# Transformer layers with forgetting, dilated and gated linear attention, plus feed-forward

A Trainium2 kernel in Tile, and a series of changes to it. Each change is traced through the code, then its result is given.

The kernel runs 256 tokens of width 2048 through two layers, and every large weight matrix streams from HBM as `[P, 4, 512]` tiles through the three slots of tag `raw`. The Scalar engine copies each half tile into an F32R high part and the Vector engine subtracts it to get a low part, so `mm3` forms each product from three matmuls. `gemm` accumulates the two 128-row halves of the tokens in two PSUM tiles, and between units `pump` steps Python generators that emit norms, attention, convolution and gated linear attention. Most SBUF activations rotate through 33 slots that `alloc` and `free` hand out by index. The generators' `yield` points and the `ready` tests fix the order in which instructions are emitted, and Tile derives the semaphores from the reads and writes of each tile.

## The inputs

The reference program's inputs, by name, type and shape:

~~~text
x: float32 [1, 256, 2048]
positions: int32 [1, 256]
mix_norm: float32 [1, 2048]
ffn_norm: float32 [1, 2048]
fox_w_in: float32 [1, 2048, 6160]
fox_b_f: float32 [1, 16]
fox_q_gain: float32 [1, 128]
fox_k_gain: float32 [1, 128]
fox_w_out: float32 [1, 2048, 2048]
mla_w_in: float32 [0, 2048, 1088]
mla_q_a_gain: float32 [0, 512]
mla_kv_a_gain: float32 [0, 512]
mla_w_q_b: float32 [0, 512, 3072]
mla_w_kv_b: float32 [0, 512, 4096]
mla_q_gain: float32 [0, 192]
mla_k_gain: float32 [0, 192]
mla_w_out: float32 [0, 2048, 2048]
sb_w_in: float32 [0, 2048, 6144]
sb_q_gain: float32 [0, 128]
sb_k_gain: float32 [0, 128]
sb_w_out: float32 [0, 2048, 2048]
sgu_w_in: float32 [0, 2048, 4096]
sgu_v_gain: float32 [0, 2048]
sgu_w_s: float32 [0, 16, 128, 128]
sgu_b_s: float32 [0, 16, 128]
sgu_w_out: float32 [0, 2048, 2048]
ffn_w_up: float32 [1, 2048, 11264]
ffn_conv_w: float32 [1, 3, 11264]
ffn_conv_b: float32 [1, 11264]
ffn_w_down: float32 [1, 5632, 2048]
norm1_g_2: float32 [1, 2048]
w_in_2: float32 [1, 2048, 6160]
gla_gate_w2_2: float32 [1, 16, 512]
gla_gate_b_2: float32 [1, 512]
gla_onorm_g_2: float32 [1, 256]
q_norm_g_2: float32 [1, 128]
k_norm_g_2: float32 [1, 128]
rel_bias_2: float32 [32, 8]
w_out_2: float32 [1, 2048, 2048]
norm2_g_2: float32 [1, 2048]
w_gate_2: float32 [1, 2048, 5632]
w_up_2: float32 [1, 2048, 5632]
w_down_2: float32 [1, 5632, 2048]
~~~

## The kernel

This version passes the check below.

~~~python
from collections import deque
from contextlib import ExitStack
import numpy as np
import concourse.bass as bass
import concourse.tile as tile
from concourse import mybir
from concourse._compat import with_exitstack
F32 = mybir.dt.float32
F32R = mybir.dt.float32r
BF16 = mybir.dt.bfloat16
I32 = mybir.dt.int32
AF = mybir.ActivationFunctionType
ALU = mybir.AluOpType
AX = mybir.AxisListType
P = 128
D = 2048
S = 256
KG = D // 512
DFF = 5632
JF = DFF // 512
EPS = 1e-6
NEG = -1e30
BIG = 3.0e38
C_MIX, C_FFN, C_N1, C_N2 = 0, 16, 32, 48
C_QG, C_KG, C_Q2, C_K2 = 64, 65, 66, 67
C_ON, C_GB, C_CB, C_CW, C_BF = 68, 70, 74, 162, 426
NCOLS = 442
K_LNC, K_TRI, K_ONE, K_ID, K_GM, K_SEL = 0, 256, 384, 512, 640, 768
NCONST = 784
NSLOT = 33
NRAW = 3
NSPL = 5
LEAD = 4
WARM = 2
PE_CONV = 8
@with_exitstack
def fox_gla_dilated_kernel(
    ctx: ExitStack,
    tc: tile.TileContext,
    x: bass.AP,
    x_t: bass.AP,
    cols_d: bass.AP,
    const_d: bass.AP,
    gate_w2: bass.AP,
    rel_d: bass.AP,
    w_n: bass.AP,
    w1: bass.AP,
    w2: bass.AP,
    w3: bass.AP,
    w4: bass.AP,
    w5: bass.AP,
    w6: bass.AP,
    w7g: bass.AP,
    w7u: bass.AP,
    w8: bass.AP,
    out: bass.AP,
):
    nc = tc.nc
    pe, act, dve, pool = nc.tensor, nc.scalar, nc.vector, nc.gpsimd
    cpool = ctx.enter_context(tc.tile_pool(name="const", bufs=1))
    rawp = ctx.enter_context(tc.tile_pool(name="raw", bufs=NRAW))
    splp = ctx.enter_context(tc.tile_pool(name="spl", bufs=NSPL))
    slots = ctx.enter_context(tc.tile_pool(name="slots", bufs=1))
    small = ctx.enter_context(tc.tile_pool(name="small", bufs=2))
    accp = ctx.enter_context(tc.tile_pool(name="acc", bufs=4, space=bass.MemoryType.PSUM))
    sidep = ctx.enter_context(tc.tile_pool(name="side", bufs=4, space=bass.MemoryType.PSUM))
    dramp = ctx.enter_context(tc.tile_pool(name="scratch", bufs=1, space=bass.MemoryType.DRAM))
    free_slots = deque(range(NSLOT))
    slot_of = {}
    def alloc(shape, dt, name):
        i = free_slots.popleft()
        t = slots.tile([P] + shape, dt, tag=f"s{i}", name=name)
        slot_of[id(t)] = (i, t)
        return t
    def free(*ts):
        for t in ts:
            i, _ = slot_of.pop(id(t))
            free_slots.append(i)
    cols = cpool.tile([P, NCOLS], F32, name="cols")
    const = cpool.tile([P, NCONST], F32, name="const")
    mhalf = cpool.tile([P, 16], F32, name="mhalf")
    ident = const[:, K_ID:K_ID + P]
    def side(shape, name):
        return sidep.tile([P] + shape, F32, tag="b", name=name)
    def col(c, n=1):
        return cols[:, c:c + n]
    def hi_of(out_, in_, scale=None):
        if scale is None:
            act.copy(out_, in_)
        else:
            act.activation(out=out_, in_=in_, func=AF.Copy, scale=scale)
    def lo_of(out_, in_, hi, scale=None):
        if scale is None:
            dve.tensor_tensor(out=out_, in0=in_, in1=hi.bitcast(F32), op=ALU.subtract)
        else:
            dve.scalar_tensor_tensor(
                out=out_, in0=in_, scalar=scale, in1=hi.bitcast(F32), op0=ALU.mult, op1=ALU.subtract
            )
    def mm3(out_, xh, xl, wh, wl, first, last):
        pe.matmul(out_, xh, wh, start=first, stop=False)
        pe.matmul(out_, xh, wl, start=False, stop=False)
        pe.matmul(out_, xl, wh, start=False, stop=last)
    x_tiles = []
    plan = []
    raw_t = {}
    spl_t = {}
    def prep_x(kg, kts=range(4)):
        for kt in kts:
            d = x_tiles[kg * 2 + kt // 2][:, kt % 2]
            g_ = col(C_MIX + kg * 4 + kt)
            hi_of(d[:, 0], xr[kg][:, kt], g_)
            lo_of(d[:, 1], xr[kg][:, kt], d[:, 0], g_)
            if kt == 3:
                pool.tensor_tensor(out=xr[kg], in0=xr[kg], in1=xr[kg], op=ALU.mult)
                if kg:
                    pool.tensor_tensor(out=xr[0], in0=xr[0], in1=xr[kg], op=ALU.add)
                    free(xr[kg])
    next_dma = [0]
    next_spl = [0]
    def dma_to(i):
        while next_dma[0] <= min(i, len(plan) - 1):
            k = next_dma[0]
            t = rawp.tile([P, 4, 512], F32, tag="raw", name="raw")
            src = plan[k].rearrange("p (k c) -> p k c", c=512)
            if k == 0:
                for q in range(4):
                    load_x(0, q)
                    nc.sync.dma_start(out=t[:, q], in_=src[:, q])
            else:
                if k < KG:
                    load_x(k)
                if k < 3:
                    for q in (slice(0, 2), slice(2, 4)):
                        nc.sync.dma_start(out=t[:, q], in_=src[:, q])
                else:
                    nc.sync.dma_start(out=t, in_=src)
                if k == 5:
                    nc.sync.dma_start(out=const, in_=const_d)
                    nc.sync.dma_start(out=wn, in_=w_n.rearrange("p (a k c) -> p a k c", a=2, c=16))
                if 16 <= k < 20:
                    c = k - 16
                    h[c] = alloc([2, 512], F32, f"h{c}")
                    nc.sync.dma_start(out=h[c], in_=x[:, c * 512:(c + 1) * 512].rearrange("(t p) c -> p t c", p=P))
            raw_t[k] = t
            next_dma[0] += 1
    def split_to(u, mid=None):
        while next_spl[0] <= min(u, 2 * len(plan) - 1):
            k = next_spl[0]
            dma_to(k // 2 + NRAW - 1)
            if k in (2, 4, 6):
                prep_x(k // 2)
            r = raw_t[k // 2][:, (k % 2) * 2:(k % 2) * 2 + 2]
            wh = splp.tile([P, 2, 512], F32R, tag="wh", name="wh")
            wl = splp.tile([P, 2, 512], F32R, tag="wl", name="wl")
            if k == 0:
                for q in range(2):
                    if q:
                        mid()
                    hi_of(wh[:, q], r[:, q])
                    lo_of(wl[:, q], r[:, q], wh[:, q])
            else:
                hi_of(wh, r)
                lo_of(wl, r, wh)
            spl_t[k] = (wh, wl)
            if k % 2:
                raw_t.pop(k // 2)
            next_spl[0] += 1
    fast = []
    slow = deque()
    rate = [1]
    def step(g):
        try:
            next(g)
            return True
        except StopIteration:
            return False
    def pump():
        for g in list(fast):
            if not step(g):
                fast.remove(g)
        for _ in range(rate[0]):
            while slow and not step(slow[0]):
                slow.popleft()
    def start_fast(g):
        if step(g):
            fast.append(g)
    unit = [0]
    def gemm(xt, kgs, evac, ready=None, last=False):
        acc = [accp.tile([P, 512], F32, tag="a", name=f"acc{t}") for t in range(2)]
        n = 0
        tot = 4 * len(kgs)
        for kg in kgs:
            while ready is not None and not ready(kg):
                pump()
            for half in range(2):
                u = unit[0]
                unit[0] += 1
                split_to(u + LEAD)
                wh, wl = spl_t.pop(u)
                xx = xt[kg * 2 + half]
                for t in range(2):
                    sl = slice(t * P, (t + 1) * P)
                    for kk in range(2):
                        mm3(acc[t], xx[:, kk, 0, sl], xx[:, kk, 1, sl], wh[:, kk], wl[:, kk],
                            n + kk == 0, n + kk == tot - 1)
                n += 2
                if last:
                    free(xx)
                if n == tot:
                    start_fast(evac(acc))
                else:
                    pump()
    def rstd(ms, n, dim, name):
        r = small.tile([P, n], F32, tag="rs" + name, name="rs" + name)
        pool.tensor_scalar(out=r, in0=ms, scalar1=1.0 / dim, scalar2=EPS, op0=ALU.mult, op1=ALU.add)
        pool.tensor_tensor(out=r, in0=r, in1=mhalf[:, 0:n], op=ALU.pow)
        return r
    def sumsq(ss, cb, h):
        for t in range(2):
            j = small.tile([P, 512], BF16, tag="junk", name="junk", bufs=1)
            act.activation(out=j, in_=h[:, t], func=AF.Square, accum_out=ss[:, t, cb:cb + 1])
    def row_rstd(ss, name):
        ms = small.tile([P, 2], F32, tag="ms" + name, name="ms" + name)
        dve.tensor_reduce(out=ms, in_=ss, axis=AX.X, op=ALU.add)
        return rstd(ms, 2, D, name)
    h = {}
    xr = [alloc([4, S], F32, f"xr{i}") for i in range(KG)]
    wn = cpool.tile([P, 2, 16, 16], F32, name="wn")
    gqk = cpool.tile([P, 2], F32, name="gqk")
    def load_x(i, kt=None):
        src = x_t[i].rearrange("p (k c) -> p k c", c=S)
        if kt is None:
            nc.sync.dma_start(out=xr[i], in_=src)
        else:
            nc.sync.dma_start(out=xr[i][:, kt], in_=src[:, kt])
    rows = {}
    def new_t(n, name):
        return [alloc([2, 2, S], F32R, f"{name}{i}") for i in range(n)]
    def transposes(src, dst, gains):
        for half in range(2):
            ps = side([2, S], "tp")
            d = dst[half]
            for kk in range(2):
                kt = half * 2 + kk
                for t in range(2):
                    pe.transpose(ps[:, kk, t * P:(t + 1) * P], src[:, t, kt * P:(kt + 1) * P], ident)
            if gains is None:
                hi_of(d[:, :, 0], ps)
                lo_of(d[:, :, 1], ps, d[:, :, 0])
            else:
                for kk in range(2):
                    kt = half * 2 + kk
                    hi_of(d[:, kk, 0], ps[:, kk], gains(kt))
                    lo_of(d[:, kk, 1], ps[:, kk], d[:, kk, 0], gains(kt))
    def flip(src, dst):
        sv = src.rearrange("p t (k q c) -> p t k q c", q=4, c=32)
        dv = dst.rearrange("p k (t r) -> p t k r", t=2)
        for i in range(4):
            for j in range(4):
                dve.transpose(out=dv[32 * j:32 * j + 32, :, :, 32 * i:32 * i + 32], in_=sv[32 * i:32 * i + 32, :, :, j])
                if j % 2:
                    yield
    def split_flipped(y, dst, gains):
        for half in range(2):
            d = dst[half]
            if gains is None:
                sl = slice(half * 2, half * 2 + 2)
                hi_of(d[:, :, 0], y[:, sl])
                lo_of(d[:, :, 1], y[:, sl], d[:, :, 0])
            else:
                for kk in range(2):
                    kt = half * 2 + kk
                    hi_of(d[:, kk, 0], y[:, kt], gains(kt))
                    lo_of(d[:, kk, 1], y[:, kt], d[:, kk, 0], gains(kt))
    def resid(cb, ss, tt, gcol, rname, done):
        def evac(acc):
            for t in range(2):
                dve.tensor_tensor(out=h[cb][:, t], in0=acc[t], in1=h[cb][:, t], op=ALU.add)
            gains = lambda kt: col(gcol + cb * 4 + kt)
            yield
            if cb < KG - 1:
                sumsq(ss, cb, h[cb])
                y = alloc([4, S], F32, "flip")
                yield from flip(h[cb], y)
                d = new_t(2, rname)
                split_flipped(y, d, gains)
                free(y)
                tt.extend(d)
                done.add(cb)
            else:
                while len(tt) < 2 * cb:
                    yield
                tt.extend(new_t(2, rname))
                transposes(h[cb], tt[cb * 2:cb * 2 + 2], gains)
                done.add(cb)
                sumsq(ss, cb, h[cb])
            if cb == KG - 1:
                rows[rname] = row_rstd(ss, rname)
        return evac
    def logsig(z, n, shape):
        def tl(name):
            return small.tile([P] + shape, F32, tag="ls" + name + str(n), name="ls" + name, bufs=1)
        e, u, l = tl("e"), tl("u"), tl("l")
        act.activation(out=e, in_=z, func=AF.Abs)
        act.activation(out=e, in_=e, func=AF.Exp, scale=-1.0)
        yield
        dve.tensor_scalar(out=u, in0=e, scalar1=1.0, scalar2=None, op0=ALU.add)
        act.activation(out=l, in_=u, func=AF.Ln)
        yield
        dve.scalar_tensor_tensor(out=u, in0=u, scalar=-1.0, in1=e, op0=ALU.add, op1=ALU.subtract)
        dve.tensor_tensor(out=l, in0=l, in1=u, op=ALU.subtract)
        dve.scalar_tensor_tensor(out=z, in0=z, scalar=0.0, in1=l, op0=ALU.min, op1=ALU.subtract)
    def head_norm(q):
        sq = alloc([2, 512], F32, "sq")
        act.activation(out=sq, in_=q, func=AF.Square)
        ms = small.tile([P, 8], F32, tag="hms", name="hms")
        dve.tensor_reduce(out=ms, in_=sq.rearrange("p t (n d) -> p (t n) d", d=P), axis=AX.X, op=ALU.add)
        free(sq)
        r = rstd(ms, 8, P, "h")
        qv = q.rearrange("p t (n d) -> p (t n) d", d=P)
        pool.tensor_tensor(out=qv, in0=qv, in1=r.unsqueeze(2).to_broadcast([P, 8, P]), op=ALU.mult)
    def plain(name, box, key, r, norm=False, flipped=False, gain=None):
        def evac(acc):
            while r not in rows:
                yield
            t_ = alloc([2, 512], F32, name)
            for t in range(2):
                act.activation(out=t_[:, t], in_=acc[t], func=AF.Copy, scale=rows[r][:, t:t + 1])
            if norm:
                head_norm(t_)
            if not flipped:
                box[key] = t_
                return
            for _ in range(3 if norm else 1):
                yield
            y = alloc([4, S], F32, name + "f")
            yield from flip(t_, y)
            free(t_)
            if gain is not None:
                act.activation(out=y, in_=y, func=AF.Copy, scale=gain)
            box[key + "f"] = y
        return evac
    def attention(box, gqk, bias_of, ot, done, tag, flipped, ready=None):
        qt, sm, pt = {}, {}, {}
        def s1(i):
            q, k = box["q"], box["k"]
            ps = side([4, P], "qk")
            sl = slice(i * P, (i + 1) * P)
            for t in range(2):
                pe.transpose(ps[:, t], q[:, t, sl], ident)
            for t in range(2):
                pe.transpose(ps[:, 2 + t], k[:, t, sl], ident)
            qk = qt[i] = alloc([2, S], F32, "qkt")
            dve.tensor_scalar(out=qk[:, 0], in0=ps[:, 0:2], scalar1=gqk, scalar2=None, op0=ALU.mult)
            act.copy(qk[:, 1], ps[:, 2:4])
            if i == 3:
                free(q, k)
        def s2(i):
            if i in qt:
                qk = qt.pop(i)
                a, c = qk[:, 0], qk[:, 1]
            else:
                qk = None
                a, c = box["qf"][:, i], box["kf"][:, i]
            pb = alloc([2, 384], F32, "pb")
            b0, b1 = bias_of(i, pb[:, 1])
            ps = side([384], "sc")
            pe.matmul(ps[:, 0:P], a[:, 0:P], c[:, 0:P], start=True, stop=True)
            pe.matmul(ps[:, P:384], a[:, P:S], c, start=True, stop=True)
            if qk is not None:
                free(qk)
            elif i == 3:
                free(box["qf"], box["kf"])
            p_ = pb[:, 0]
            st = small.tile([P, 4], F32, tag="st", name="st", bufs=4)
            for t, (sl, b) in enumerate(((slice(0, P), b0), (slice(P, 384), b1))):
                dve.tensor_tensor_reduce(
                    out=p_[:, sl], in0=ps[:, sl], in1=b, scale=-1.0, scalar=BIG,
                    op0=ALU.add, op1=ALU.min, accum_out=st[:, t:t + 1],
                )
                act.activation(
                    out=p_[:, sl], in_=p_[:, sl], func=AF.Exp, scale=-1.0, bias=st[:, t:t + 1],
                    accum_out=st[:, 2 + t:3 + t],
                )
            dve.reciprocal(out=st[:, 2:4], in_=st[:, 2:4])
            for t, sl in enumerate((slice(0, P), slice(P, 384))):
                dve.tensor_scalar(out=p_[:, sl], in0=p_[:, sl], scalar1=st[:, 2 + t:3 + t], scalar2=None, op0=ALU.mult)
            sm[i] = pb
        def s3(i):
            pb = sm.pop(i)
            p_ = pb[:, 0]
            ps = side([3, P], "pt")
            for c in range(3):
                pe.transpose(ps[:, c], p_[:, c * P:(c + 1) * P], ident)
            free(pb)
            pt[i] = alloc([3, P], F32, "pts")
            act.copy(pt[i], ps)
        def s4(i):
            v = box["v"]
            p_ = pt.pop(i)
            ps = side([S], "ov")
            sl = slice(i * P, (i + 1) * P)
            pe.matmul(ps[:, 0:P], v[:, 0, sl], p_[:, 0], start=True, stop=True)
            pe.matmul(ps[:, P:S], v[:, 0, sl], p_[:, 1], start=True, stop=False)
            pe.matmul(ps[:, P:S], v[:, 1, sl], p_[:, 2], start=False, stop=True)
            free(p_)
            d = ot[i // 2]
            hi_of(d[:, i % 2, 0], ps)
            lo_of(d[:, i % 2, 1], ps, d[:, i % 2, 0])
            if i == 3:
                free(v)
                done.add(tag)
        if not flipped:
            for _ in range(3 * rate[0]):
                yield
        while flipped and "kf" not in box:
            yield
        for s_ in ((s2, s3) if flipped else (s1, s2, s3)):
            while s_ is s2 and ready is not None and not ready():
                yield
            for i in range(4):
                s_(i)
                yield
        while "v" not in box:
            yield
        for i in range(4):
            s4(i)
            yield
    def run_all():
        order1 = [i * 4 + g for g in range(4) for i in range(3)]
        for cb in order1:
            plan.extend(w1[cb, kg] for kg in range(KG))
        for cb in range(4):
            plan.extend(w2[cb, kg] for kg in range(KG))
        for j in range(JF):
            for cb in (j, JF + j):
                plan.extend(w3[cb, kg] for kg in range(KG))
        for cb in range(4):
            plan.extend(w4[cb, kg] for kg in range(JF))
        order5 = [6, 8, 10, 7, 9, 11, 0, 1, 2, 3, 4, 5]
        for cb in order5:
            plan.extend(w5[cb, kg] for kg in range(KG))
        kgs6 = [2, 3, 0, 1]
        for cb in range(4):
            plan.extend(w6[cb, kg] for kg in kgs6)
        for j in range(JF):
            for w in (w7g, w7u):
                plan.extend(w[j, kg] for kg in range(KG))
        for cb in range(4):
            plan.extend(w8[cb, kg] for kg in range(JF))
        nc.scalar.dma_start(out=cols, in_=cols_d)
        pool.memset(mhalf, -0.5)
        act.copy(mhalf[:, 8:16], mhalf[:, 0:8])
        dma_to(0)
        dma_to(2)
        warm = alloc([512], F32, "warm")
        dve.memset(warm, 0.0)
        ps = side([512], "warm")
        for _ in range(WARM):
            pe.matmul(ps, warm[:, 0:P], warm, start=True, stop=True)
        free(warm)
        x_tiles.extend(new_t(2 * KG, "x"))
        xt = x_tiles
        prep_x(0, (0,))
        split_to(0, mid=lambda: prep_x(0, (1,)))
        prep_x(0, (2, 3))
        split_to(1)
        def x_rstd():
            for _ in range(9):
                yield
            ss = small.tile([P, S], F32, tag="xss", name="xss", bufs=1)
            dve.tensor_reduce(out=ss, in_=xr[0].rearrange("p k c -> p c k"), axis=AX.X, op=ALU.add)
            free(xr[0])
            ones = small.tile([P, 2], F32, tag="ones", name="ones", bufs=1)
            pool.memset(ones, 1.0)
            yield
            ps = side([2, 2], "xms")
            for t in range(2):
                pe.matmul(ps[:, t], ss[:, t * P:(t + 1) * P], ones, start=True, stop=True)
            ms = small.tile([P, 2], F32, tag="msr1", name="msr1")
            dve.tensor_copy(ms, ps[:, :, 0])
            rows["r1"] = rstd(ms, 2, D, "r1")
            for i, (a, b) in enumerate(((C_QG, C_KG), (C_Q2, C_K2))):
                dve.scalar_tensor_tensor(out=gqk[:, i:i + 1], in0=col(a), scalar=P ** -0.5, in1=col(b),
                                         op0=ALU.mult, op1=ALU.mult)
        cum = cpool.tile([P, 2, 16], F32, name="cum")
        ckb = [None] * 4
        def narrow(tt, raw, box):
            wh = alloc([16, 32], F32R, "wnarrow")
            hi_of(wh[:, :, 0:16], raw)
            lo_of(wh[:, :, 16:32], raw, wh[:, :, 0:16])
            for _ in range(2):
                yield
            ps = side([2, S], "nar")
            for k in range(16):
                pe.matmul(ps[0:32].rearrange("p a c -> p (a c)"), wh[:, k],
                          tt[k // 2][:, k % 2].rearrange("p a c -> p (a c)"), start=k == 0, stop=k == 15)
            free(wh)
            f = alloc([2, S], F32, "narf")
            act.copy(f[0:32], ps[0:32])
            for _ in range(2):
                yield
            po = side([2, 16], "narow")
            for t in range(2):
                for a in range(2):
                    pe.matmul(po[:, t], f[0:32, a, t * P:(t + 1) * P], const[0:32, K_SEL:K_SEL + 16],
                              start=a == 0, stop=a == 1)
            free(f)
            box.append(po)
        def fgate():
            got = []
            yield from narrow(xt, wn[:, 0], got)
            ps = got[0]
            while "r1" not in rows:
                yield
            z = small.tile([P, 2, 16], F32, tag="fz", name="fz", bufs=1)
            for t in range(2):
                dve.scalar_tensor_tensor(out=z[:, t], in0=ps[:, t], scalar=rows["r1"][:, t:t + 1],
                                         in1=col(C_BF, 16), op0=ALU.mult, op1=ALU.add)
            yield from logsig(z, 0, [2, 16])
            yield
            yield
            tri, one = const[:, K_TRI:K_TRI + P], const[:, K_ONE:K_ONE + P]
            pc = side([2, 16], "cum")
            pe.matmul(pc[:, 0], tri, z[:, 0], start=True, stop=True)
            pe.matmul(pc[:, 1], one, z[:, 0], start=True, stop=False)
            pe.matmul(pc[:, 1], tri, z[:, 1], start=False, stop=True)
            pt = side([S], "cumt")
            pe.matmul(pt[0:16, 0:S], z[:, 0], const[:, K_TRI:K_TRI + S], start=True, stop=False)
            pe.matmul(pt[0:16, P:S], z[:, 1], tri, start=False, stop=True)
            dve.tensor_copy(cum, pc)
            cs = alloc([S], F32, "cumts")
            dve.tensor_copy(cs[0:16], pt[0:16])
            sc = dramp.tile([16, S], F32, name="cum_dram")
            pool.dma_start(out=sc, in_=cs[0:16])
            free(cs)
            for g in range(4):
                ckb[g] = alloc([4, S], F32, f"ckb{g}")
                pool.dma_start(out=ckb[g], in_=sc[g * 4:(g + 1) * 4, :].unsqueeze(0).to_broadcast([P, 4, S]))
        ot = {}
        done1 = set()
        def fox_bias(g):
            def f(i, b):
                hd = g * 4 + i
                ck = ckb[g]
                pool.tensor_scalar(out=b[:, 0:P], in0=ck[:, i, 0:P], scalar1=-1.0, scalar2=cum[:, 0, hd:hd + 1],
                                   op0=ALU.mult, op1=ALU.add)
                pool.tensor_scalar(out=b[:, P:384], in0=ck[:, i], scalar1=-1.0, scalar2=cum[:, 1, hd:hd + 1],
                                   op0=ALU.mult, op1=ALU.add)
                for sl in (slice(0, P), slice(S, 384)):
                    pool.affine_select(out=b[:, sl], in_=b[:, sl], pattern=[[-1, P]], compare_op=ALU.is_ge,
                                       fill=NEG, base=0, channel_multiplier=1)
                if i == 3:
                    free(ck)
                return b[:, 0:P], b[:, P:384]
            return f
        for g in range(4):
            box = {}
            if g == 0:
                start_fast(x_rstd())
            gemm(xt, range(KG), plain("q", box, "q", "r1", True, g < 3, gqk[:, 0:1]))
            if g == 0:
                start_fast(fgate())
            gemm(xt, range(KG), plain("k", box, "k", "r1", True, g < 3))
            ot[2 * g], ot[2 * g + 1] = new_t(2, "o")
            slow.append(attention(box, gqk[:, 0:1], fox_bias(g), (ot[2 * g], ot[2 * g + 1]), done1, g, g < 3,
                                  lambda: ckb[3] is not None))
            if g == 3:
                rate[0] = 2
            gemm(xt, range(KG), plain("v", box, "v", "r1"), last=g == 3)
        tt = []
        ss = small.tile([P, 2, 4], F32, tag="ss", name="ss")
        d2 = set()
        for cb in range(4):
            gemm(ot, range(KG), resid(cb, ss, tt, C_FFN, "r2", d2), ready=lambda kg: kg in done1, last=cb == 3)
        rate[0] = 1
        gt = {}
        def conv_evac(j, part, keep):
            cb = part * JF + j
            def evac(acc):
                y = alloc([4, S], F32, "y")
                on_pe = j >= PE_CONV
                u_ = y.rearrange("p a c -> p (a c)").rearrange("p (t c) -> p t c", t=2)
                for t in range(2):
                    if not on_pe:
                        act.activation(out=u_[:, t], in_=acc[t], func=AF.Copy, scale=rows["r2"][:, t:t + 1])
                        continue
                    act.activation(out=y[:, t::2], in_=acc[t].rearrange("p (a c) -> p a c", a=2), func=AF.Copy,
                                   scale=rows["r2"][:, t:t + 1])
                yield
                if not on_pe:
                    f = alloc([4, S], F32, "flip")
                    yield from flip(u_, f)
                for half in range(2):
                    if on_pe:
                        ps = side([2, S], "up")
                        for kk in range(2):
                            for t in range(2):
                                pe.transpose(ps[:, kk, t * P:(t + 1) * P], y[:, half * 2 + t, kk * P:(kk + 1) * P],
                                             ident)
                    else:
                        ps = f[:, half * 2:half * 2 + 2]
                    if not on_pe:
                        tp = alloc([2, 2, S], F32, "taps")
                        for kk in range(2):
                            ch = cb * 4 + half * 2 + kk
                            act.activation(out=y[:, half * 2 + kk], in_=ps[:, kk], func=AF.Identity,
                                           scale=col(C_CW + 176 + ch), bias=col(C_CB + ch))
                            for d in (1, 2):
                                act.activation(out=tp[:, d - 1, kk, 0:S - d], in_=ps[:, kk, 0:S - d], func=AF.Copy,
                                               scale=col(C_CW + 176 - 88 * d + ch))
                        for d in (1, 2):
                            yy = y[:, half * 2:half * 2 + 2, d:S]
                            pool.tensor_tensor(out=yy, in0=yy, in1=tp[:, d - 1, :, 0:S - d], op=ALU.add)
                        free(tp)
                        yield
                        continue
                    for kk in range(2):
                        ch = cb * 4 + half * 2 + kk
                        yy = y[:, half * 2 + kk]
                        act.activation(out=yy, in_=ps[:, kk], func=AF.Identity, scale=col(C_CW + 176 + ch),
                                       bias=col(C_CB + ch))
                        dve.scalar_tensor_tensor(out=yy[:, 1:S], in0=ps[:, kk, 0:S - 1], scalar=col(C_CW + 88 + ch),
                                                 in1=yy[:, 1:S], op0=ALU.mult, op1=ALU.add)
                        dve.scalar_tensor_tensor(out=yy[:, 2:S], in0=ps[:, kk, 0:S - 2], scalar=col(C_CW + ch),
                                                 in1=yy[:, 2:S], op0=ALU.mult, op1=ALU.add)
                    yield
                if not on_pe:
                    free(f)
                if part == 0:
                    act.activation(out=y, in_=y, func=AF.Silu)
                    keep[j] = y
                    return
                sg = keep.pop(j)
                pool.tensor_tensor(out=y, in0=y, in1=sg, op=ALU.mult)
                free(sg)
                yield
                for half in range(2):
                    d = gt[2 * j + half] = new_t(1, "g")[0]
                    sl = slice(half * 2, half * 2 + 2)
                    hi_of(d[:, :, 0], y[:, sl])
                    lo_of(d[:, :, 1], y[:, sl], d[:, :, 0])
                free(y)
            return evac
        keep = {}
        for j in range(JF):
            for part in range(2):
                gemm(tt, range(KG), conv_evac(j, part, keep), ready=lambda kg: kg in d2,
                     last=part == 1 and j == JF - 1)
        ss = small.tile([P, 2, 4], F32, tag="ss", name="ss")
        d4 = set()
        tt = []
        for cb in range(4):
            gemm(gt, range(JF), resid(cb, ss, tt, C_N1, "r3", d4), ready=lambda kg: 2 * kg + 1 in gt,
                 last=cb == 3)
        rel = [alloc([4, S], F32, f"rel{i}") for i in range(2)]
        for i in range(2):
            nc.gpsimd.dma_start(out=rel[i], in_=rel_d[:, i * 4:(i + 1) * 4])
            for k in range(4):
                pool.tensor_tensor(out=rel[i][:, k], in0=rel[i][:, k], in1=const[:, K_LNC:K_LNC + S], op=ALU.add)
        mt = {}
        d5 = set()
        def dil_bias(g):
            def f(i, _):
                b = rel[g][:, i]
                if i == 3:
                    free(rel[g])
                return b[:, P:S], b[:, 0:S]
            return f
        def gates():
            got = []
            yield from narrow(tt, wn[:, 1], got)
            ps = got[0]
            ga = small.tile([P, 2, 16], F32, tag="fz", name="ga", bufs=1)
            for t in range(2):
                dve.tensor_scalar(out=ga[:, t], in0=ps[:, t], scalar1=rows["r3"][:, t:t + 1], scalar2=None, op0=ALU.mult)
            yield
            pt = side([S], "gat")
            for t in range(2):
                pe.transpose(pt[0:16, t * P:(t + 1) * P], ga[:, t], ident)
            gat = alloc([S], F32, "gat")
            dve.tensor_copy(gat[0:16], pt[0:16])
            yield
            z = alloc([4, S], F32, "z")
            for half in range(2):
                ps = side([2, S], "gp")
                for kk in range(2):
                    hd = half * 2 + kk
                    pe.matmul(ps[:, kk], gw2[0:16, hd * P:(hd + 1) * P], gat[0:16], start=True, stop=True)
                for kk in range(2):
                    hd = half * 2 + kk
                    act.activation(out=z[:, hd], in_=ps[:, kk], func=AF.Identity, bias=col(C_GB + hd))
            free(gw2, gat)
            yield
            e, u, l = (alloc([4, S], F32, n) for n in "eul")
            act.activation(out=e, in_=z, func=AF.Abs)
            act.activation(out=e, in_=e, func=AF.Exp, scale=-1.0)
            dve.tensor_scalar(out=u, in0=e, scalar1=1.0, scalar2=None, op0=ALU.add)
            yield
            act.activation(out=l, in_=u, func=AF.Ln)
            dve.scalar_tensor_tensor(out=u, in0=u, scalar=-1.0, in1=e, op0=ALU.add, op1=ALU.subtract)
            yield
            dve.tensor_tensor(out=l, in0=l, in1=u, op=ALU.subtract)
            dve.scalar_tensor_tensor(out=z, in0=z, scalar=0.0, in1=l, op0=ALU.min, op1=ALU.subtract)
            yield
            dve.tensor_scalar(out=z, in0=z, scalar1=1.0 / 16.0, scalar2=None, op0=ALU.mult)
            pool.memset(u, 1.0)
            pool.memset(u.rearrange("p h (n c) -> p (h n) c", c=64)[:, :, 0:1], 0.0)
            yield
            b = e
            dve.tensor_tensor_scan(out=b.rearrange("p h c -> p (h c)"), data0=u.rearrange("p h c -> p (h c)"),
                                   data1=z.rearrange("p h c -> p (h c)"), initial=0.0, op0=ALU.mult, op1=ALU.add)
            yield
            b4 = b.rearrange("p h (n c) -> p (h n) c", c=64)
            dve.tensor_tensor(out=z.rearrange("p h (n c) -> p (h n) c", c=64),
                              in0=b4[:, :, 63:64].to_broadcast([P, 16, 64]), in1=b4, op=ALU.subtract)
            act.activation(out=u, in_=b, func=AF.Exp)
            yield
            act.activation(out=l, in_=b, func=AF.Exp, scale=-1.0)
            act.activation(out=z, in_=z, func=AF.Exp)
            free(e)
            G["eb"], G["enb"], G["ed"] = u, l, z
        def gla():
            while "eb" not in G:
                yield
            eb, enb, ed = G["eb"], G["enb"], G["ed"]
            qtt, ktt, kdt = (alloc([4, S], F32, n) for n in ("qtt", "ktt", "kdt"))
            for name in ("q", "k"):
                while name + "f" not in G:
                    yield
                src = G[name + "f"]
                if name == "q":
                    dve.scalar_tensor_tensor(out=qtt, in0=src, scalar=P ** -0.5, in1=eb, op0=ALU.mult, op1=ALU.mult)
                else:
                    dve.tensor_tensor(out=ktt, in0=src, in1=enb, op=ALU.mult)
                    yield
                    pool.tensor_tensor(out=kdt, in0=src, in1=ed, op=ALU.mult)
                yield
                free(src)
            free(enb, ed)
            kd = alloc([2, 512], F32, "kd")
            at = alloc([2, 4, P], F32, "at")
            pool.memset(at, 0.0)
            gm = const[:, K_GM:K_GM + P].bitcast(I32).unsqueeze(1).to_broadcast([P, 4, P])
            for t in range(2):
                sl = slice(t * P, (t + 1) * P)
                ps = side([4, P], "kd")
                for hd in range(4):
                    pe.transpose(ps[:, hd], kdt[:, hd, sl], ident)
                act.copy(kd[:, t], ps.rearrange("p h d -> p (h d)"))
                yield
                ps = side([4, P], "at")
                for hd in range(4):
                    pe.matmul(ps[:, hd], ktt[:, hd, sl], qtt[:, hd, sl], start=True, stop=True)
                dve.copy_predicated(at[:, t], gm, ps)
                yield
            free(ktt, kdt)
            while "v1" not in G:
                yield
            v = [G["v0"], G["v1"]]
            st = []
            for n in range(3):
                t, r0 = n // 2, (n % 2) * 64
                s_ = alloc([4, S], F32, "state")
                for pr in range(2):
                    ps = side([2, S], "cs")
                    for kk in range(2):
                        hd = pr * 2 + kk
                        pe.matmul(ps[:, kk], kd[r0:r0 + 64, t, hd * P:(hd + 1) * P],
                                  v[pr][r0:r0 + 64, t, kk * S:(kk + 1) * S], start=True, stop=True)
                    if n == 0:
                        act.copy(s_[:, pr * 2:pr * 2 + 2], ps)
                    else:
                        for kk in range(2):
                            hd = pr * 2 + kk
                            dve.scalar_tensor_tensor(
                                out=s_[:, hd], in0=st[-1][:, hd], scalar=eb[:, hd, n * 64 + 63:n * 64 + 64],
                                in1=ps[:, kk], op0=ALU.mult, op1=ALU.add)
                st.append(s_)
                yield
            free(kd)
            o = [alloc([2, 512], F32, f"o{i}") for i in range(2)]
            ssq = small.tile([P, 2, 4], F32, tag="ssq", name="ssq", bufs=1)
            for pr in range(2):
                for t in range(2):
                    ps = side([2, S], "o")
                    for kk in range(2):
                        hd = pr * 2 + kk
                        vv = v[pr][:, t, kk * S:(kk + 1) * S]
                        if t == 0:
                            pe.matmul(ps[0:64, kk], at[:, t, hd, 0:64], vv, start=True, stop=True)
                            pe.matmul(ps[64:128, kk], at[:, t, hd, 64:128], vv, start=True, stop=False)
                        else:
                            pe.matmul(ps[:, kk], at[:, t, hd], vv, start=True, stop=False)
                        for p_ in range(2):
                            n = t * 2 + p_
                            if n == 0:
                                continue
                            pe.matmul(ps[p_ * 64:p_ * 64 + 64, kk], qtt[:, hd, n * 64:(n + 1) * 64], st[n - 1][:, hd],
                                      start=False, stop=True)
                    act.copy(o[pr][:, t], ps.rearrange("p k c -> p (k c)"))
                    for kk in range(2):
                        j = small.tile([P, 512], BF16, tag="junk", name="junk", bufs=1)
                        act.activation(out=j[:, 0:S], in_=o[pr][:, t, kk * S:(kk + 1) * S], func=AF.Square,
                                       accum_out=ssq[:, t, pr * 2 + kk:pr * 2 + kk + 1])
                    yield
            free(at, eb, qtt, *st, *v)
            r = rstd(ssq.rearrange("p t h -> p (t h)"), 8, S, "o")
            for pr in range(2):
                while f"r{pr}" not in G:
                    yield
                sr = G[f"r{pr}"]
                for t in range(2):
                    for kk in range(2):
                        hd = pr * 2 + kk
                        ap = o[pr][:, t, kk * S:(kk + 1) * S]
                        dve.scalar_tensor_tensor(out=ap, in0=ap, scalar=r[:, t * 4 + hd:t * 4 + hd + 1],
                                                 in1=sr[:, t, kk * S:(kk + 1) * S], op0=ALU.mult, op1=ALU.mult)
                yield
                yield
                yield
                mt[pr * 2], mt[pr * 2 + 1] = new_t(2, "m")
                transposes(o[pr], (mt[pr * 2], mt[pr * 2 + 1]), lambda kt: col(C_ON + kt % 2))
                free(sr, o[pr])
                d5.add(pr)
        def silu_evac(key):
            def evac(acc):
                t_ = alloc([2, 512], F32, key)
                for t in range(2):
                    act.activation(out=t_[:, t], in_=acc[t], func=AF.Silu, scale=rows["r3"][:, t:t + 1])
                G[key] = t_
                return
                yield
            return evac
        gw2 = alloc([512], F32, "gw2")
        nc.gpsimd.dma_start(out=gw2[0:16], in_=gate_w2)
        G = {}
        for g in range(2):
            box = {}
            if g == 1:
                start_fast(gates())
            gemm(tt, range(KG), plain("q", box, "q", "r3", True, True, gqk[:, 1:2]), ready=lambda kg: kg in d4)
            gemm(tt, range(KG), plain("k", box, "k", "r3", True, True))
            mt[4 + 2 * g], mt[5 + 2 * g] = new_t(2, "m")
            slow.append(attention(box, gqk[:, 1:2], dil_bias(g), (mt[4 + 2 * g], mt[5 + 2 * g]), d5, 2 + g, True))
            gemm(tt, range(KG), plain("v", box, "v", "r3"))
        slow.append(gla())
        for cb, key in enumerate(("q", "k", "v0", "v1")):
            gemm(tt, range(KG), plain(key, G, key, "r3", False, cb < 2))
        gemm(tt, range(KG), silu_evac("r0"))
        gemm(tt, range(KG), silu_evac("r1"), last=True)
        rate[0] = 2
        ss = small.tile([P, 2, 4], F32, tag="ss", name="ss")
        d6 = set()
        tt = []
        for cb in range(4):
            gemm(mt, kgs6, resid(cb, ss, tt, C_N2, "r4", d6), ready=lambda kg: kg in d5, last=cb == 3)
        rate[0] = 1
        gt2 = {}
        def gate_evac(j):
            def evac(acc):
                t_ = alloc([2, 512], F32, "sg")
                for t in range(2):
                    act.activation(out=t_[:, t], in_=acc[t], func=AF.Silu, scale=rows["r4"][:, t:t + 1])
                keep[j] = t_
                return
                yield
            return evac
        def up_evac(j):
            def evac(acc):
                t_ = keep.pop(j)
                for t in range(2):
                    dve.scalar_tensor_tensor(out=t_[:, t], in0=acc[t], scalar=rows["r4"][:, t:t + 1], in1=t_[:, t],
                                             op0=ALU.mult, op1=ALU.mult)
                yield
                if j < JF - 1:
                    y = alloc([4, S], F32, "flip")
                    yield from flip(t_, y)
                    d = new_t(2, "g")
                    split_flipped(y, d, None)
                    free(y)
                else:
                    d = new_t(2, "g")
                    transposes(t_, d, None)
                gt2[2 * j], gt2[2 * j + 1] = d
                free(t_)
            return evac
        for j in range(JF):
            gemm(tt, range(KG), gate_evac(j), ready=lambda kg: kg in d6)
            gemm(tt, range(KG), up_evac(j), last=j == JF - 1)
        def out_evac(cb):
            def evac(acc):
                for t in range(2):
                    n = 2 if cb == KG - 1 and t else 1
                    for q in range(n):
                        sl = slice(q * 512 // n, (q + 1) * 512 // n)
                        dve.tensor_tensor(out=h[cb][:, t, sl], in0=acc[t][:, sl], in1=h[cb][:, t, sl], op=ALU.add)
                        (nc.sync, nc.scalar)[q].dma_start(
                            out=out[t * P:(t + 1) * P, cb * 512 + sl.start:cb * 512 + sl.stop], in_=h[cb][:, t, sl])
                return
                yield
            return evac
        for cb in range(4):
            gemm(gt2, range(JF), out_evac(cb), ready=lambda kg: 2 * kg + 1 in gt2)
    with tc.manual_schedule():
        run_all()
def _tiles(w):
    k, n = w.shape
    return np.ascontiguousarray(
        w.reshape(k // 512, 4, P, n // 512, 512).transpose(3, 0, 2, 1, 4)
    ).reshape(n // 512, k // 512, P, 2048)
def _column(v):
    return v.reshape(-1, P).T
def _bucket(dist):
    safe = np.maximum(dist, 1)
    large = 16 + (np.log(safe / 16) / np.log(2048 / 16) * 16).astype(np.int64)
    return np.where(dist < 16, dist, np.minimum(large, 31)).astype(np.int64)
def _layout(inputs):
    g = {k: np.asarray(v) for k, v in inputs.items()}
    x = g["x"][0]
    cols = np.concatenate([
        _column(g["mix_norm"][0]), _column(g["ffn_norm"][0]), _column(g["norm1_g_2"][0]), _column(g["norm2_g_2"][0]),
        _column(g["fox_q_gain"][0]), _column(g["fox_k_gain"][0]), _column(g["q_norm_g_2"][0]),
        _column(g["k_norm_g_2"][0]), _column(g["gla_onorm_g_2"][0]), _column(g["gla_gate_b_2"][0]),
        _column(g["ffn_conv_b"][0]), *(_column(g["ffn_conv_w"][0][t]) for t in range(3)),
        np.broadcast_to(g["fox_b_f"][0][None, :], (P, 16)),
    ], axis=1)
    i, j = np.arange(P)[:, None], np.arange(S)[None, :]
    dist = P + i - j
    count = (dist >= 0) * ((dist <= 128).astype(np.int64) + (dist % 4 == 0) + (dist % 16 == 0))
    lnc = np.where(count > 0, np.log(np.maximum(count, 1)), NEG).astype(np.float32)
    a, b = np.arange(P)[:, None], np.arange(P)[None, :]
    tri = (a <= b).astype(np.float32)
    gmask = ((a // 64 == b // 64) & (a <= b)).astype(np.float32)
    const = np.concatenate([lnc, tri, np.ones((P, P), np.float32), np.eye(P, dtype=np.float32), gmask,
                            (a % 16 == np.arange(16)[None, :]).astype(np.float32)], axis=1)
    rel = g["rel_bias_2"][_bucket(np.maximum(dist, 0))].transpose(0, 2, 1)
    w1, w5 = g["fox_w_in"][0], g["w_in_2"][0]
    narrow = lambda w: w.reshape(16, P, 16).transpose(1, 0, 2).reshape(P, 256)
    arrays = {
        "x": x,
        "x_t": x.T.reshape(4, 4, P, S).transpose(0, 2, 1, 3).reshape(4, P, 4 * S),
        "cols": cols,
        "const": const,
        "gate_w2": g["gla_gate_w2_2"][0],
        "rel": rel,
        "w_n": np.concatenate([narrow(w1[:, 6144:6160]), narrow(w5[:, 3072:3088])], axis=1),
        "w1": _tiles(w1[:, :6144]),
        "w2": _tiles(g["fox_w_out"][0]),
        "w3": _tiles(g["ffn_w_up"][0]),
        "w4": _tiles(g["ffn_w_down"][0]),
        "w5": _tiles(np.concatenate([w5[:, :3072], w5[:, 3088:]], axis=1)),
        "w6": _tiles(g["w_out_2"][0]),
        "w7g": _tiles(g["w_gate_2"][0]),
        "w7u": _tiles(g["w_up_2"][0]),
        "w8": _tiles(g["w_down_2"][0]),
    }
    return {k: np.ascontiguousarray(v) for k, v in arrays.items()}
def kernel(**inputs):
    import concourse.bacc as _bacc
    from concourse.bass_utils import run_bass_kernel_spmd as _run
    nc = _bacc.Bacc("TRN2", target_bir_lowering=False, num_devices=1)
    arrays, args = {}, []
    for name, a in _layout(inputs).items():
        arrays[f"in_{name}_dram"] = a
        args.append(nc.dram_tensor(f"in_{name}_dram", a.shape, mybir.dt.from_np(a.dtype), kind="ExternalInput").ap())
    args.append(nc.dram_tensor("out_0_dram", (S, D), F32, kind="ExternalOutput").ap())
    with tile.TileContext(nc) as tc:
        fox_gla_dilated_kernel(tc, *args)
    r = _run(nc, [arrays], core_ids=[0])
    return r.results[0]["out_0_dram"].reshape(1, S, D)
~~~

## The check

Each version is built for the chip and then run in the instruction-level simulator with its race detector on. The run must end, and the outputs must be finite and agree with the reference within bounds. A version can fail by a data race (a PSUM bank conflict among them), a semaphore race, a deadlock, NaN or inf, wrong values, a read of memory that it has not written, or a refusal by the build. The simulator fills memory that was never written with NaN and refuses most reads of bytes that still belong to an earlier tile. Tile gives a tile its slot at its first write; tiles of one tag take their slots in the order in which the code first writes them, while other ready work may be reordered; a deadlock over slots is found when the kernel is built.

## Change 1, to the kernel above

This one passes the check and is taken as given; a later change starts from it.

~~~diff
--- before.py
+++ after.py
@@ -453,12 +453,13 @@
         act.copy(mhalf[:, 8:16], mhalf[:, 0:8])
         dma_to(0)
         dma_to(2)
-        warm = alloc([512], F32, "warm")
-        dve.memset(warm, 0.0)
-        ps = side([512], "warm")
-        for _ in range(WARM):
-            pe.matmul(ps, warm[:, 0:P], warm, start=True, stop=True)
-        free(warm)
+        if WARM:
+            warm = alloc([2, 512], F32, "warm")
+            dve.memset(warm[:, 0], 0.0)
+            ps = side([512], "warm")
+            for _ in range(WARM):
+                pe.matmul(ps, warm[:, 0, 0:P], warm[:, 0], start=True, stop=True)
+            free(warm)
         x_tiles.extend(new_t(2 * KG, "x"))
         xt = x_tiles
         prep_x(0, (0,))
@@ -560,14 +561,15 @@
                 start_fast(x_rstd())
             gemm(xt, range(KG), plain("q", box, "q", "r1", True, g < 3, gqk[:, 0:1]))
             if g == 0:
-                start_fast(fgate())
+                fg = fgate()
+                start_fast(fg)
             gemm(xt, range(KG), plain("k", box, "k", "r1", True, g < 3))
             ot[2 * g], ot[2 * g + 1] = new_t(2, "o")
             slow.append(attention(box, gqk[:, 0:1], fox_bias(g), (ot[2 * g], ot[2 * g + 1]), done1, g, g < 3,
                                   lambda: ckb[3] is not None))
             if g == 3:
                 rate[0] = 2
-            gemm(xt, range(KG), plain("v", box, "v", "r1"), last=g == 3)
+            gemm(xt, range(KG), plain("v", box, "v", "r1", False), last=g == 3)
         tt = []
         ss = small.tile([P, 2, 4], F32, tag="ss", name="ss")
         d2 = set()
@@ -660,6 +662,7 @@
                 pool.tensor_tensor(out=rel[i][:, k], in0=rel[i][:, k], in1=const[:, K_LNC:K_LNC + S], op=ALU.add)
         mt = {}
         d5 = set()
+        r4ready = lambda kg: kg in d4
         def dil_bias(g):
             def f(i, _):
                 b = rel[g][:, i]
@@ -839,11 +842,11 @@
             box = {}
             if g == 1:
                 start_fast(gates())
-            gemm(tt, range(KG), plain("q", box, "q", "r3", True, True, gqk[:, 1:2]), ready=lambda kg: kg in d4)
+            gemm(tt, range(KG), plain("q", box, "q", "r3", True, True, gqk[:, 1:2]), ready=r4ready)
             gemm(tt, range(KG), plain("k", box, "k", "r3", True, True))
             mt[4 + 2 * g], mt[5 + 2 * g] = new_t(2, "m")
             slow.append(attention(box, gqk[:, 1:2], dil_bias(g), (mt[4 + 2 * g], mt[5 + 2 * g]), d5, 2 + g, True))
-            gemm(tt, range(KG), plain("v", box, "v", "r3"))
+            gemm(tt, range(KG), plain("v", box, "v", "r3", False))
         slow.append(gla())
         for cb, key in enumerate(("q", "k", "v0", "v1")):
             gemm(tt, range(KG), plain(key, G, key, "r3", False, cb < 2))
~~~

## Change 2, on top of change 1

~~~diff
--- before.py
+++ after.py
@@ -129,11 +129,7 @@
             else:
                 if k < KG:
                     load_x(k)
-                if k < 3:
-                    for q in (slice(0, 2), slice(2, 4)):
-                        nc.sync.dma_start(out=t[:, q], in_=src[:, q])
-                else:
-                    nc.sync.dma_start(out=t, in_=src)
+                nc.sync.dma_start(out=t, in_=src)
                 if k == 5:
                     nc.sync.dma_start(out=const, in_=const_d)
                     nc.sync.dma_start(out=wn, in_=w_n.rearrange("p (a k c) -> p a k c", a=2, c=16))
@@ -198,12 +194,12 @@
                 split_to(u + LEAD)
                 wh, wl = spl_t.pop(u)
                 xx = xt[kg * 2 + half]
-                for t in range(2):
-                    sl = slice(t * P, (t + 1) * P)
-                    for kk in range(2):
+                for kk in range(2):
+                    for t in range(2):
+                        sl = slice(t * P, (t + 1) * P)
                         mm3(acc[t], xx[:, kk, 0, sl], xx[:, kk, 1, sl], wh[:, kk], wl[:, kk],
-                            n + kk == 0, n + kk == tot - 1)
-                n += 2
+                            n == 0, n == tot - 1)
+                    n += 1
                 if last:
                     free(xx)
                 if n == tot:
@@ -253,13 +249,13 @@
                     hi_of(d[:, kk, 0], ps[:, kk], gains(kt))
                     lo_of(d[:, kk, 1], ps[:, kk], d[:, kk, 0], gains(kt))
     def flip(src, dst):
-        sv = src.rearrange("p t (k q c) -> p t k q c", q=4, c=32)
-        dv = dst.rearrange("p k (t r) -> p t k r", t=2)
-        for i in range(4):
-            for j in range(4):
-                dve.transpose(out=dv[32 * j:32 * j + 32, :, :, 32 * i:32 * i + 32], in_=sv[32 * i:32 * i + 32, :, :, j])
-                if j % 2:
-                    yield
+        for t in range(2):
+            for i in range(4):
+                rows_ = src(t)[32 * i:32 * i + 32]
+                c0 = t * P + 32 * i
+                for j in range(4):
+                    dve.transpose(out=dst[32 * j:32 * j + 32, :, c0:c0 + 32], in_=rows_[:, :, j])
+                yield
     def split_flipped(y, dst, gains):
         for half in range(2):
             d = dst[half]
@@ -281,7 +277,7 @@
             if cb < KG - 1:
                 sumsq(ss, cb, h[cb])
                 y = alloc([4, S], F32, "flip")
-                yield from flip(h[cb], y)
+                yield from flip(lambda t: h[cb][:, t].rearrange("p (k q c) -> p k q c", q=4, c=32), y)
                 d = new_t(2, rname)
                 split_flipped(y, d, gains)
                 free(y)
@@ -334,7 +330,7 @@
             for _ in range(3 if norm else 1):
                 yield
             y = alloc([4, S], F32, name + "f")
-            yield from flip(t_, y)
+            yield from flip(lambda t: t_[:, t].rearrange("p (k q c) -> p k q c", q=4, c=32), y)
             free(t_)
             if gain is not None:
                 act.activation(out=y, in_=y, func=AF.Copy, scale=gain)
@@ -592,7 +588,7 @@
                 yield
                 if not on_pe:
                     f = alloc([4, S], F32, "flip")
-                    yield from flip(u_, f)
+                    yield from flip(lambda t: u_[:, t].rearrange("p (k q c) -> p k q c", q=4, c=32), f)
                 for half in range(2):
                     if on_pe:
                         ps = side([2, S], "up")
@@ -602,29 +598,15 @@
                                              ident)
                     else:
                         ps = f[:, half * 2:half * 2 + 2]
-                    if not on_pe:
-                        tp = alloc([2, 2, S], F32, "taps")
-                        for kk in range(2):
-                            ch = cb * 4 + half * 2 + kk
-                            act.activation(out=y[:, half * 2 + kk], in_=ps[:, kk], func=AF.Identity,
-                                           scale=col(C_CW + 176 + ch), bias=col(C_CB + ch))
-                            for d in (1, 2):
-                                act.activation(out=tp[:, d - 1, kk, 0:S - d], in_=ps[:, kk, 0:S - d], func=AF.Copy,
-                                               scale=col(C_CW + 176 - 88 * d + ch))
-                        for d in (1, 2):
-                            yy = y[:, half * 2:half * 2 + 2, d:S]
-                            pool.tensor_tensor(out=yy, in0=yy, in1=tp[:, d - 1, :, 0:S - d], op=ALU.add)
-                        free(tp)
-                        yield
-                        continue
+                    eng = dve if on_pe else pool
                     for kk in range(2):
                         ch = cb * 4 + half * 2 + kk
                         yy = y[:, half * 2 + kk]
                         act.activation(out=yy, in_=ps[:, kk], func=AF.Identity, scale=col(C_CW + 176 + ch),
                                        bias=col(C_CB + ch))
-                        dve.scalar_tensor_tensor(out=yy[:, 1:S], in0=ps[:, kk, 0:S - 1], scalar=col(C_CW + 88 + ch),
+                        eng.scalar_tensor_tensor(out=yy[:, 1:S], in0=ps[:, kk, 0:S - 1], scalar=col(C_CW + 88 + ch),
                                                  in1=yy[:, 1:S], op0=ALU.mult, op1=ALU.add)
-                        dve.scalar_tensor_tensor(out=yy[:, 2:S], in0=ps[:, kk, 0:S - 2], scalar=col(C_CW + ch),
+                        eng.scalar_tensor_tensor(out=yy[:, 2:S], in0=ps[:, kk, 0:S - 2], scalar=col(C_CW + ch),
                                                  in1=yy[:, 2:S], op0=ALU.mult, op1=ALU.add)
                     yield
                 if not on_pe:
@@ -878,7 +860,7 @@
                 yield
                 if j < JF - 1:
                     y = alloc([4, S], F32, "flip")
-                    yield from flip(t_, y)
+                    yield from flip(lambda t: t_[:, t].rearrange("p (k q c) -> p k q c", q=4, c=32), y)
                     d = new_t(2, "g")
                     split_flipped(y, d, None)
                     free(y)
@@ -894,12 +876,8 @@
         def out_evac(cb):
             def evac(acc):
                 for t in range(2):
-                    n = 2 if cb == KG - 1 and t else 1
-                    for q in range(n):
-                        sl = slice(q * 512 // n, (q + 1) * 512 // n)
-                        dve.tensor_tensor(out=h[cb][:, t, sl], in0=acc[t][:, sl], in1=h[cb][:, t, sl], op=ALU.add)
-                        (nc.sync, nc.scalar)[q].dma_start(
-                            out=out[t * P:(t + 1) * P, cb * 512 + sl.start:cb * 512 + sl.stop], in_=h[cb][:, t, sl])
+                    dve.tensor_tensor(out=h[cb][:, t], in0=acc[t], in1=h[cb][:, t], op=ALU.add)
+                    (nc.sync, nc.scalar)[t].dma_start(out=out[t * P:(t + 1) * P, cb * 512:(cb + 1) * 512], in_=h[cb][:, t])
                 return
                 yield
             return evac
~~~

The change loads each later raw tile whole, alternates both accumulators in `gemm`, flips one row half at a time, adds the convolution taps by `eng.scalar_tensor_tensor`, and stores output halves on two queues. Two things are to be checked: whether `flip` writes every block of `dst` from the matching block of `src(t)`, and whether `scalar_tensor_tensor` is an instruction the build accepts on `pool`.

`src(t)` is a view of 4 x 4 x 32 columns, so `rows_[:, :, j]` holds columns `128k + 32j + c` of rows `128t + 32i + r`. The transpose puts them at partitions `32j + c`, index `k` and columns `c0 + r`, where `c0 = t * P + 32 * i`. Two halves, four `i` and four `j` give 32 transposes of four 32 x 32 blocks. That is all 128 blocks of a `[P, 4, S]` tile, each written once from its own source, so `flip` is right.

`PE_CONV = 8`, so for `j` from 0 to 7 `on_pe` is false and `eng` is `pool`. The operands `f`, `y` and `cols` lie in SBUF, so GpSimd could reach them; what decides is the instruction. `scalar_tensor_tensor` belongs to the Vector engine alone, and every other use in the kernel is on `dve`.

The generator of `j = 0`, `part = 0` yields once after its activations and eight times in `flip`. The ninth `pump()` after its start reaches `eng.scalar_tensor_tensor(out=yy[:, 1:S], ...` on `pool`, and the build stops there.

Verdict: the build refuses it.

Result: the version was refused by the build.

~~~text
ValueError: I-3862: Engine Pool is invalid for TensorScalarPtr instruction. Must be DVE. A scalar_tensor_tensor runs only on the Vector engine (DVE), and the compiler refuses the program. Use nc.vector.scalar_tensor_tensor
  line 208, in gemm: pump()
  line 175, in pump: if not step(g):
  line 169, in step: next(g)
  line 607, in evac: eng.scalar_tensor_tensor(out=yy[:, 1:S], in0=ps[:, kk, 0:S - 1], scalar=col(C_CW + 88 + ch),
~~~

## Change 3, to the kernel above

~~~diff
--- before.py
+++ after.py
@@ -129,11 +129,7 @@
             else:
                 if k < KG:
                     load_x(k)
-                if k < 3:
-                    for q in (slice(0, 2), slice(2, 4)):
-                        nc.sync.dma_start(out=t[:, q], in_=src[:, q])
-                else:
-                    nc.sync.dma_start(out=t, in_=src)
+                nc.sync.dma_start(out=t, in_=src)
                 if k == 5:
                     nc.sync.dma_start(out=const, in_=const_d)
                     nc.sync.dma_start(out=wn, in_=w_n.rearrange("p (a k c) -> p a k c", a=2, c=16))
~~~

The change loads raw weight tiles 1 and 2 with one DMA each instead of two half-tile DMAs, as later tiles already are. Two things are to be checked: whether the single transfer writes every part of `t` that `split_to` reads through `raw_t`, and whether the order of first writes to tag `raw` still lets `NRAW` slots serve the loads that `dma_to` runs ahead.

`src` is `plan[k]` viewed as `p (k c) -> p k c` with `c=512`, so it has the shape `[P, 4, 512]` of `t`. The removed loop covered quarters 0:2 and 2:4 for `k` of 1 and 2; `nc.sync.dma_start(out=t, in_=src)` covers the same four quarters. `split_to` reads `raw_t[k // 2][:, (k % 2) * 2:(k % 2) * 2 + 2]`, one of those halves, and Tile makes that read wait for the transfer. The first half of tiles 1 and 2 now becomes readable when the whole tile has landed, which changes time and not bytes.

`dma_to` writes raw tiles in increasing `k`, and this order is kept. `dma_to(0)` and `dma_to(2)` put tiles 0, 1 and 2 into the three slots of `NRAW = 3`. Before the splits of raw tile `m`, `dma_to(k // 2 + NRAW - 1)` asks for tile `m + 2`, which needs the slot of tile `m - 1`. The reads of that tile, units `2m - 2` and `2m - 1`, have already been emitted, and what they wait for, earlier loads and the matmuls that release `wh` and `wl` slots, was emitted before them. No load waits on work behind it.

Verdict: it passes the check.

Result: the version passed the check.

## Change 4, to the kernel above

~~~diff
--- before.py
+++ after.py
@@ -600,29 +600,15 @@
                                              ident)
                     else:
                         ps = f[:, half * 2:half * 2 + 2]
-                    if not on_pe:
-                        tp = alloc([2, 2, S], F32, "taps")
-                        for kk in range(2):
-                            ch = cb * 4 + half * 2 + kk
-                            act.activation(out=y[:, half * 2 + kk], in_=ps[:, kk], func=AF.Identity,
-                                           scale=col(C_CW + 176 + ch), bias=col(C_CB + ch))
-                            for d in (1, 2):
-                                act.activation(out=tp[:, d - 1, kk, 0:S - d], in_=ps[:, kk, 0:S - d], func=AF.Copy,
-                                               scale=col(C_CW + 176 - 88 * d + ch))
-                        for d in (1, 2):
-                            yy = y[:, half * 2:half * 2 + 2, d:S]
-                            pool.tensor_tensor(out=yy, in0=yy, in1=tp[:, d - 1, :, 0:S - d], op=ALU.add)
-                        free(tp)
-                        yield
-                        continue
+                    eng = dve if on_pe else pool
                     for kk in range(2):
                         ch = cb * 4 + half * 2 + kk
                         yy = y[:, half * 2 + kk]
                         act.activation(out=yy, in_=ps[:, kk], func=AF.Identity, scale=col(C_CW + 176 + ch),
                                        bias=col(C_CB + ch))
-                        dve.scalar_tensor_tensor(out=yy[:, 1:S], in0=ps[:, kk, 0:S - 1], scalar=col(C_CW + 88 + ch),
+                        eng.scalar_tensor_tensor(out=yy[:, 1:S], in0=ps[:, kk, 0:S - 1], scalar=col(C_CW + 88 + ch),
                                                  in1=yy[:, 1:S], op0=ALU.mult, op1=ALU.add)
-                        dve.scalar_tensor_tensor(out=yy[:, 2:S], in0=ps[:, kk, 0:S - 2], scalar=col(C_CW + ch),
+                        eng.scalar_tensor_tensor(out=yy[:, 2:S], in0=ps[:, kk, 0:S - 2], scalar=col(C_CW + ch),
                                                  in1=yy[:, 2:S], op0=ALU.mult, op1=ALU.add)
                     yield
                 if not on_pe:
~~~

The change removes the `taps` tile from the flipped convolution path and adds both shifted taps with `scalar_tensor_tensor`, issued on `pool` there and on `dve` in the `on_pe` path. Two things are to be checked: whether each shifted tap reads unmodified values of `f` while `y` is updated in place, and whether the build accepts `scalar_tensor_tensor` with these operands on `pool`.

`flip` has filled `f` before the `half` loop begins, and `ps = f[:, half * 2:half * 2 + 2]` is only read from there on. The Identity activation writes `yy` from `ps[:, kk]`, and the two taps add `ps[:, kk, 0:S - 1]` and `ps[:, kk, 0:S - 2]` into `yy[:, 1:S]` and `yy[:, 2:S]`. The in-place operand `in1` has the same range as `out`, and the shifted operand comes from `f`, a different slot. The columns `C_CW + 88 + ch` and `C_CW + ch` are those of the removed loop, so the arithmetic holds.

`PE_CONV = 8` makes `on_pe` false for `j` from 0 to 7, which selects `pool`. All operands are in SBUF, so GpSimd's lack of a PSUM port is not the matter. The removed code gave `pool` only a `tensor_tensor` add and left the per-channel scale to `act`. A `scalar_tensor_tensor` is an instruction of the Vector engine alone.

The first evacuation, `j = 0` and `part = 0`, yields once and then eight times in `flip`. The ninth `pump()` after its start steps it to `eng.scalar_tensor_tensor(out=yy[:, 1:S], ...`, which the build cannot place on `pool`.

Verdict: the build refuses it.

Result: the version was refused by the build.

~~~text
ValueError: I-3702: Engine Pool is invalid for TensorScalarPtr instruction. Must be DVE. A scalar_tensor_tensor runs only on the Vector engine (DVE), and the compiler refuses the program. Use nc.vector.scalar_tensor_tensor
  line 212, in gemm: pump()
  line 179, in pump: if not step(g):
  line 173, in step: next(g)
  line 609, in evac: eng.scalar_tensor_tensor(out=yy[:, 1:S], in0=ps[:, kk, 0:S - 1], scalar=col(C_CW + 88 + ch),
~~~
